# A change to a kernel

A Trainium2 kernel in raw Bass. Each change is traced through the code before it is run; then its result is given, and at the end why.

## The inputs

From the reference program:

~~~python
D_MODEL = 1024
BATCH = 1
SEQ = 512
DEPTH = 1
MEM_LEN = 256
D_MIX = D_MODEL
HEAD_DIM = 64
SG_WIDTH = D_MIX // 2
SG_GROUPS = SG_WIDTH // HEAD_DIM
SG_CHUNK = 128
NSA_WIDTH = D_MIX - SG_WIDTH
NSA_HEADS = NSA_WIDTH // HEAD_DIM
NSA_KV_HEADS = 2
NSA_GROUP = NSA_HEADS // NSA_KV_HEADS
KV_WIDTH = NSA_KV_HEADS * HEAD_DIM
N_BRANCH = 3
CMP_BLOCK = 32
CMP_STRIDE = 16
CMP_HIDDEN = 256
SLC_BLOCK = 64
SLC_TOPK = 16
WINDOW = 512
Q_BLOCK = 128
FORCE_SCORE = 1e4
IN_COLS = 2 * SG_WIDTH + NSA_WIDTH + 6 * KV_WIDTH + NSA_HEADS * N_BRANCH
MEM_HEADS = 4
MEM_HEAD_DIM = 128
D_FF = 4 * D_MODEL
EPS = 1e-6
DEPTH_2 = 2
CTX_LEN = 256
GRID_W = 64
BLOCK = 128
WINDOW_2 = 128
ROPE_BASE = 10000.0
NEG_INF = -1e30
H_A = 8
HKV_A = 2
G_A = H_A // HKV_A
HD_A = 64
SCALE_A = HD_A ** -0.5
H_B = 8
Q_LORA = 384
KV_LORA = 256
NOPE_B = 64
ROPE_B = 32
V_B = 64
SCALE_B = (NOPE_B + ROPE_B) ** -0.5
W_C = 512
CONV_K = 3
W_BRANCH = 512
D_IN = sum(IN_SIZES)
_drawn_inputs = setup_inputs
def setup_inputs(seed=0):
    out = dict(first_inputs(seed))
    for name, value in second_inputs(seed + 1).items():
        if name != "x":
            out[name + "_2"] = value
    return out
def setup_inputs(seed=0):
    import zlib
    import numpy as np
    out = dict(_drawn_inputs(seed))
    spreads = {}
    factors = {'sg_ln_g': 3.626,
     'sg_ln_b': 8.0,
     'q_norm_g': 4.827,
     'k_norm_g': 4.498,
     'cmp_b1': 4.65,
     'cmp_b2': 2.822,
     'norm_mem_g': 8.0,
     'mem_kv_norm_g': 8.0,
     'mem_q_norm_g': 8.0,
     'mem_k_norm_g': 8.0,
     'ctx_2': 3.513,
     'b_mod_2': 5.667,
     'g_post_2': 4.857,
     'sink_2': 8.0,
     'g_qa_2': 8.0,
     'w_qb_2': 3.324,
     'g_kva_2': 8.0}
    for name, (base, spread) in spreads.items():
        noise = np.random.default_rng([zlib.crc32(name.encode()), seed]).standard_normal(out[name].shape)
        drawn = base * np.exp(spread * noise) if base else spread * noise
        out[name] = jnp.asarray(drawn.astype(out[name].dtype))
    for name, factor in factors.items():
        out[name] = (out[name] * factor).astype(out[name].dtype)
    return out
~~~

## The kernel

This version passes the check below. Parts that the changes do not touch are left out, as marked.

~~~python
from contextlib import ExitStack
from dataclasses import dataclass
from typing import Any, Callable
import numpy as np
import concourse.bass as bass
from concourse import mybir
F32 = mybir.dt.float32
F32R = mybir.dt.float32r
BF16 = mybir.dt.bfloat16
ACT = mybir.ActivationFunctionType
ALU = mybir.AluOpType
AX = mybir.AxisListType
EPS = 1e-6
NEG = -1e30
NX = 512
NC = 256
NT = NX + NC
# ... lines 18 to 34 left out
class Marks:
    def __init__(self, nc, scope, known):
        self.nc, self.scope, self.known = nc, scope, known
# ... lines 38 to 42 left out
    def done(self, name, *key):
        assert (name, *key) not in self.table, (name, key)
        home = HOME.get(name, name)
        self.count[home] = self.count.get(home, 0) + 1
        self.table[(name, *key)] = self.count[home]
        return self.sem(home), 1
    def landed(self, name, *key):
        self.count[name] = self.count.get(name, 0) + 16
        self.table[(name, *key)] = self.count[name]
        return self.sem(name), 16
    def at(self, name, *key):
        return self.sem(HOME.get(name, name)), self.known[(name, *key)] if self.known else 1
# ... lines 55 to 62 left out
        before, self.free[i] = self.free[i], freed
# ... lines 64 to 70 left out
class Block:
# ... lines 72 to 84 left out
    def of(self, W):
# ... lines 86 to 99 left out
    owner, order, half, at, open_ = [(0, None)] * 8, 0, 0, 0, False
# ... lines 101 to 131 left out
    rows, at = {}, [0, 0, 0]
# ... lines 133 to 144 left out
def const_arrays():
# ... lines 146 to 160 left out
    rb = np.zeros((128, 96))
# ... lines 162 to 191 left out
def weight_blocks(I, C):
# ... lines 193 to 215 left out
    W = I["w_in"][0]
# ... lines 217 to 248 left out
    at = 12
# ... lines 250 to 262 left out
    for l in range(2):
        W = I["w_in_2"][l]
# ... lines 265 to 307 left out
def build(nc, I, C, out, known):
    ctx = ExitStack()
    with ctx:
        marks = Marks(nc, ctx, known and known["marks"])
        done, landed, at = marks.done, marks.landed, marks.at
        rings = {name: Ring(n, known and known[name]) for name, n in
                 (("ps", 4), ("sa", 4), ("sd", 3), ("rb", 2), ("rs", 4), ("sx", 2))}
        ps, sa, sd, rb, rs, sx = rings.values()
# ... lines 316 to 318 left out
        of = {}
# ... lines 320 to 327 left out
        def sb(name, *shape, dt=F32, scope=ctx):
            return scope.enter_context(nc.sbuf_tensor(name, list(shape), dt))
        HH, HL = sb("HH", 128, 8, NT, dt=F32R), sb("HL", 128, 8, NT, dt=F32R)
# ... lines 331 to 337 left out
        SA = [sb(f"SA{i}", 128, NT) for i in range(4)]
# ... lines 339 to 346 left out
        SD = [sb(f"SD{i}", 128, NT) for i in range(3)]
        with ExitStack() as sk:
            KVLl = sb("KVLl", 128, 2, NT, dt=F32R, scope=sk)
        RB = [sb(f"RB{i}", 128, NT) for i in range(2)]
        RS, GX = sb("RS", 128, 5, 8), sb("GX", 128, 8)
        HS, ST, TL = sb("HS", 128, 8), sb("ST", 128, 64, 4), sb("TL", 128, 1)
        MOD, GM = sb("MOD", 128, 2, 24, 2), sb("GM", 128, 2, 2, 8, 2)
        QN, SK, LS, EP = sb("QN", 128, 8), sb("SK", 128, 16), sb("LS", 128, 3, 4), sb("EP", 128, 1)
        XD = nc.dram_tensor("xd", (128, 8 * NT), F32, kind="Internal").ap().rearrange("p (f t) -> p f t", t=NT)
# ... lines 356 to 421 left out
                    SL[i, g] = sb(f"SL{i}{g}", 128, 2, NT // 2, dt=F32R, scope=sy)
                for i in range(1, 5):
                    for g in range(2):
                        SH[i, g] = sb(f"SH{i}{g}", 128, 2, NT // 2, dt=F32R, scope=sy)
                U2 = sb("U2", 128, NT // 2, scope=sy)
        with ExitStack() as s2:
# ... lines 428 to 433 stand in the diff
            return CM[0:n, c:c + w]
        def cb(name):
            c, w = CONST_AT[name]
            return CB[:, c:c + w]
        def vec(name, i=0, r0=0, r1=128):
            r = rows[name] + i
            return VC[r0:r1, r // 128, r % 128:r % 128 + 1]
        def P(*key):
            return PS[ps[key]]
        def hx(n):
            return lambda k: (HH[:, k, 0:n], HL[:, k, 0:n])
        def place(W, u):
            return W[u.slot // 4][:, 2 * (u.slot % 4):2 * (u.slot % 4) + 2, :].rearrange("p a (b c) -> p (a b) c", c=128)
        def quarter(b, k, c):
            return WB[b.n % NW][:, k:k + 4, c:c + 128]
# ... lines 449 to 454 stand in the diff
            if in_sums(name):
                return P(name, j).rearrange("p (e c) -> p e c", c=512)[:, :, 0:n // 2]
            return P(name, j)[:, 0:n]
        def beside(name, ap):
            return ap.rearrange("p (e c) -> p e c", e=2) if in_sums(name) else ap
# ... lines 460 to 467 left out
        def steps_of(name, part, tick):
            b = of[name][part]
# ... lines 470 to 529 left out
        def a_units(l):
            units = []
            for p in range(4):
                for n in range(nts[l] // 128):
                    kvh = p // 2
                    for h in (2 * p, 2 * p + 1):
# ... lines 536 to 542 left out
                        wl = 0
                        if n < 4:
                            b0, b1 = max(0, n - 1), min(4, n + 2)
                            wl = (b1 - b0) * 128
# ... lines 547 to 628 left out
        def tensor_program(pe):
            def slot(key, *freed):
                i, before = ps.take(key if isinstance(key, tuple) else (key,), *freed)
                for m in before:
                    pe.wait_ge(*at(*m))
                return PS[i]
            def whole(b):
                pe.wait_ge(*at("wl", b.s))
                return WH[homes[b.s][0]], WL[homes[b.s][0]]
# ... lines 638 to 640 left out
            def plain(name, part, x, n, freed, ready=None):
                b = of[name][part]
                for c in range(2):
                    j = 2 * part + c
                    D = slot((name, j), *freed(j))
                    for i in range(b.kt // 4):
                        u = b.u0 + c * (b.kt // 4) + i
                        wh, wl = unit_of(u)
                        for k in range(4):
# ... lines 650 to 652 left out
                            xh, xl = x(4 * i + k)
# ... lines 654 to 660 left out
            def sums(name, part, h, freed, ready=None):
# ... lines 662 to 669 left out
                def product(i, D, x, add=False, needs=None):
                    wh, wl = unit_of(b.u0 + i)
                    for k in range(4):
                        if needs is not None and ready is not None and k % 2 == 0:
                            pe.wait_ge(*at("suml", *ready, needs, k // 2))
                        xh, xl = x(k)
# ... lines 676 to 692 left out
            def linear(name, x, width, freed, ready=None, parts=None, pace=0, after=None, cut=0):
                for b in of[name] if parts is None else [of[name][p] for p in parts]:
                    for c in range(0, b.cols, 128):
# ... lines 696 to 700 left out
                        if c == 0:
                            wh, wl = whole(b)
                        for k in range(b.kt):
# ... lines 704 to 708 left out
                            xh, xl = x(k)
# ... lines 710 to 720 left out
            def linear_pair(name, x, n, freed, ready):
                b = of[name][0]
                Ds = [slot((name, j), *freed(j)) for j in range(2)]
                wh, wl = whole(b)
                for k in range(b.kt):
                    for r in ready(k):
                        pe.wait_ge(*at(*r))
                    xh, xl = x(k)
# ... lines 729 to 737 left out
            def linear_tok(b, x, ready, ntok, *freed, pace=0):
                D = slot((b.name, b.part), *freed)
                wh, wl = whole(b)
                for i in range(ntok):
                    for k in range(8):
# ... lines 743 to 746 left out
                        xh, xl = (a[:, i * 128:(i + 1) * 128] for a in x(k))
                        to = D[:, i * 256:(i + 1) * 256]
# ... lines 749 to 764 left out
            def add_columns(D, c0, n, src, first, last):
                for c in range(n // 128):
                    t = pe.matmul(D[:, c0 + c:c0 + c + 1], src[:, c * 128:(c + 1) * 128], cm("ones")[:, 0:1],
                                  start=first and c == 0, stop=last,
                                  skip_group_check=True)
                return t
            def sum_columns_late(N, nf, n, *freed):
                D = slot(("norm", N), *freed)
                pe.wait_ge(*at("nadd", N, nf - 2))
                add_columns(D, 0, n, RB[rb[N]], True, False)
                pe.wait_ge(*at("sq", N, nf - 1))
                add_columns(D, 0, n, SA[sa[N, nf - 1]], False, True).then_inc(*done("nsum", N))
            def spread_columns(N, n):
                pe.wait_ge(*at("nrec", N))
                for c in range(n // 128):
                    t = pe.matmul(P("norm", N)[:, c * 128:(c + 1) * 128], RS[:, rs[N], c:c + 1].to_broadcast([128, 128]), cm("ident"),
                                  start=True, stop=True)
                t.then_inc(*done("nbc", N))
# ... lines 783 to 922 left out
            def mod_step(i):
# ... lines 924 to 928 left out
                W = loaded(b)
# ... lines 930 to 981 left out
            def hidden(kv):
                D = slot(("cmph", kv), ("hpre", kv))
                pe.wait_ge(*at("fb", kv))
                for u in range(2):
                    W = loaded(of[f"cw{kv}"][u])
# ... lines 987 to 990 left out
            def second(kv):
# ... lines 992 to 1001 left out
                W = loaded(of[f"cx{kv}"][0])
# ... lines 1003 to 1104 left out
            for l in range(2):
# ... lines 1106 to 1124 left out
                pe.matmul(D[0:96, 0:512], cm("rotB")[0:96, :], KL[0:96, 0:512], start=True, stop=True).then_inc(*done("rot", l, "k"))
                for half in range(2):
                    ps.order = [0, 1, 2, 3]
                    b = of[f"wqb{l}"][half]
                    wh, wl = (b.of(w) for w in whole(b))
# ... lines 1130 to 1144 left out
                    wh, wl = (b.of(w) for w in whole(b))
                    for p in range(2):
# ... lines 1147 to 1157 left out
                        for i in (2 * p, 2 * p + 1):
                            D = rope((half, i), ("rt", l, half, i))
                            pe.wait_ge(*at("qbc", l, half, i))
                            pe.matmul(D[0:96, 0:512], cm("rotB")[0:96, :], QB[0:96, i, 0:512], start=True, stop=True).then_inc(*done("rot", l, half, i))
                    for g in range(2):
                        D = slot(("vb", l, half, g), ("vb", l, half, g))
                        for i in range(3):
                            to, tok = D[:, i * 256:(i + 1) * 256], slice((3 * g + i) * 128, (3 * g + i + 1) * 128)
                            for k in range(2):
                                pe.matmul(to, KVLh[:, k, tok], wh[:, 2 + k, :], start=k == 0, stop=False)
                                pe.matmul(to, KVLh[:, k, tok], wl[:, 2 + k, :], start=False, stop=False)
                                t = pe.matmul(to, KVLl[:, k, tok], wh[:, 2 + k, :], start=False, stop=k == 1)
# ... lines 1170 to 1184 left out
                def turn_tile(j):
# ... lines 1186 to 1188 left out
                    pe.matmul(D[:, 0:512], cm("rotA"), SA[sa[src]][:, 0:512], start=True, stop=True).then_inc(*done("rot", l, *key))
# ... lines 1190 to 1196 left out
                for i, _ in enumerate(linear(f"kq{l}", hx(NT), lambda j: nt if 0 < j < 5 else NT,
                                             lambda j: [("kar", l) if j == 0 else ("tokc", f"va{l}") if j == 5 else ("qar", l, j - 1)], pace=4)):
                    if i % 2 and i > 1:
                        turn_tile(i // 2 - 1)
                attend(att[f"a{l}"], values())
                merge(0)
# ... lines 1203 to 1239 stand in the diff
                for m in before:
                    act.wait_ge(*at(*m))
                return bufs[i]
            def split_hi(s):
                b = split[s]
                if homes[s][1]:
                    act.wait_ge(*at(*homes[s][1]))
                act.wait_ge(*at(f"w{b.n % NW}", b.n))
                act.activation(b.of(WH[homes[s][0]]), b.of(WB[b.n % NW]), ACT.Copy).then_inc(*done("wh", s))
            def unit_hi(n):
                u = ring_units[n]
                b = u.b
                if u.kind in ("T1", "T3", "T4"):
                    act.wait_ge(*at("ts", n))
                    act.activation(place(WH, u), place(WT, u), ACT.Copy).then_inc(*done("wuh", n))
                else:
# ... lines 1256 to 1261 left out
                    act.activation(place(WH, u), quarter(b, u.k, u.c), ACT.Copy).then_inc(*done("wuh", n))
# ... lines 1263 to 1270 left out
            def sums_of(name, part, h):
                n = of[name][part].u0
# ... lines 1273 to 1277 left out
                act.activation(U2[:, 0:h], banks(name, part, h)[0], ACT.Copy).then_inc(*done("u1", name, part))
# ... lines 1279 to 1282 left out
            def sum_high(l, b, i, h):
                for g in range(2):
                    act.wait_ge(*at("sum", l, b, i, g))
                    act.activation(SH[i, g][:, :, 0:h], SF[i, g][:, :, 0:h], ACT.Copy).then_inc(*done("sumh", l, b, i, g))
            def begin(name, part=0):
                for s in lead[of[name][part].n]:
                    split_hi(s)
            def sq(N, f, src, ready, freed=None, k1=128, last=None):
# ... lines 1291 to 1300 left out
                act.activation(D[0:k1, 0:n], src, ACT.Square).then_inc(*done("sq", N, f))
            def root(N, n, size, freed=None):
                w = n // 128
                D = RS[:, rs.pin(N, 4)[0], :] if N == "x" else taken(rs, [RS[:, i, :] for i in range(4)], N, ("nbc", N))
                act.wait_ge(*at("nsum", N))
                act.activation(D[:, 0:w], P("norm", N)[:, 0:w], ACT.Sqrt, bias=EP[:, 0:1], scale=1.0 / size).then_inc(*done("nroot", N))
            def root_wide(N, n, size):
                act.wait_ge(*at("nsum", N))
                act.activation(RB[rb[N]][:, 0:n], P("norm", N)[:, 0:n], ACT.Sqrt, bias=EP[:, 0:1], scale=1.0 / size).then_inc(*done("nroot", N))
            def hi(N, f, dst, shift=None):
                n = dst.shape[-1]
                act.wait_ge(*at("hn", N, f))
                src = SD[sd["hn", N, f]][:, 0:n]
                if shift is None:
                    act.activation(dst, src, ACT.Copy).then_inc(*done("hh", N, f))
                else:
                    act.activation(dst, src, ACT.Identity, bias=shift).then_inc(*done("hh", N, f))
            def to_tok(name, j, m, n):
                D = taken(sa, SA, ("tok", name), ("tr", "tok", name))
                src = name if name == "gt" else {"v": "kv" + name[1:], "va": "kq" + name[2:]}[name.rstrip("01")]
                act.wait_ge(*at("lin", src, j))
                act.activation(D[0:m, 0:n], P(src, j)[0:m, 0:n], ACT.Copy).then_inc(*done("tokc", name))
            def modr(i):
# ... lines 1324 to 1326 left out
                act.activation(D[:, 0:256], P("mod", i)[:, 0:256], ACT.Copy).then_inc(*done("modr", i))
            def attend(A, after_put=None, fill=()):
                fill = iter(fill)
                for s in range(A.n + 4):
                    u = s - 3
                    if 0 <= u < A.n:
                        parts = A.units[u]["parts"]
                        for g in range(0, len(parts), 4):
                            if A.turn[u, g // 4] % 2 == 0:
# ... lines 1336 to 1339 left out
                                act.activation(A.PT[u % 3][0:w, c:e], A.T(u, g // 4)[0:w, 0:e - c], ACT.Copy).then_inc(*done("pt_a", A.name, u, g // 4))
                    if s < A.n:
# ... lines 1342 to 1351 left out
                        act.activation(Pb[:, p0:p1], A.S(s)[:, lo:w], ACT.Exp, bias=nm, accum_out=rsum,
                                       scale=1.0 if un["factor"] is None else un["factor"]).then_inc(*done("ex", A.name, s))
                    if 0 <= s - 4 < A.n and (s - 4) % A.pair == A.pair - 1:
                        w = (s - 4) // A.pair
                        un = A.units[w * A.pair]
                        if un["last"]:
                            act.wait_ge(*at("pv", A.name, w))
                            dst = after_put(*un["put"])
                            act.activation(dst, A.O(w)[:, 0:128], ACT.Copy).then_inc(*done("ohh" if A.name == "mem" else "put", *(() if A.name == "mem" else (A.name,)), *un["put"]))
                    next(fill, None)
                drain(fill)
            def attend_pairs(A, after_put, fill):
                fill = iter(fill)
                for s in range(A.steps + 3):
                    if s < A.steps:
                        for u in (2 * s, 2 * s + 1):
# ... lines 1368 to 1371 left out
                            act.activation(A.pb(u)[:, lo:w], A.S(u)[:, lo:w], ACT.Exp, bias=A.stat(u, 0), accum_out=A.stat(u, 1)).then_inc(*done("ex", A.name, u))
# ... lines 1373 to 1450 left out
            def second(kv):
# ... lines 1452 to 1460 left out
                for jh in range(2):
                    act.activation(hid[:, jh, :], P("cmpt", kv)[:, jh * 64:jh * 64 + 62], ACT.Gelu_apprx_tanh,
                                   bias=vec("cmp_b1", 2 * kv + jh)).then_inc(*done("hid", kv, jh))
# ... lines 1464 to 1613 left out
            for l in range(2):
# ... lines 1615 to 1686 left out
                def m_high(j):
                    act.wait_ge(*at("macc", 2, l, j))
                    act.activation(HH[:, j, 0:nt], M[:, j, 0:nt], ACT.Copy).then_inc(*done("mh", l, j))
                def merge(b):
                    z, g, w, h = f"z{b}{l}", f"g{b}{l}", f"b{b}{l}", nt // 2
                    def zt(j):
                        D = taken(sa, SA, ("z", b, l, j), ("yl", b, l, j))
                        act.wait_ge(*at(*made[z, j]))
                        act.activation(beside(z, D[:, 0:nt]), result(z, j, nt), ACT.Tanh, scale=0.5).then_inc(*done("zt", b, l, j))
                    def yh(j):
                        act.wait_ge(*at("zy", b, l, j))
                        act.activation(YH[:, j, 0:nt], SA[sa["z", b, l, j]][:, 0:nt], ACT.Copy).then_inc(*done("yh", b, l, j))
                    def gate(j):
                        D = taken(sa, SA, ("g", b, l, j), ("mm" if b == 1 else "macc", b, l, j))
                        act.wait_ge(*at(*made[g, j]))
                        act.activation(beside(g, D[:, 0:nt]), result(g, j, nt), ACT.Tanh, scale=0.5).then_inc(*done("gate", b, l, j))
# ... lines 1703 to 1773 left out
                act.dma_start(RPa[:, :, :], C["crope_a"]).then_inc(*landed("rpa", l))
# ... lines 1775 to 1779 left out
                def q_in(j):
                    D = taken(sa, SA, ("qa", l, j), ("ql", l, 2 * j + 1))
                    act.wait_ge(*at("lin", f"kq{l}", j + 1))
                    act.activation(D[:, 0:nt], P(f"kq{l}", j + 1)[:, 0:nt], ACT.Copy, scale=SC_A).then_inc(*done("qar", l, j))
                begin(f"kq{l}")
                KR = taken(sa, SA, ("ka", l), ("kl2", l, 1))
                act.wait_ge(*at("lin", f"kq{l}", 0))
                act.activation(KR[:, :], P(f"kq{l}", 0)[:, 0:NT], ACT.Copy).then_inc(*done("kar", l))
                q_in(0)
                act.wait_ge(*at("kra", l))
                for kvh in range(2):
                    for half in range(2):
                        t = act.activation(KAh[64 * half:64 * half + 64, kvh, :], KR[64 * kvh:64 * kvh + 64, :], ACT.Copy)
# ... lines 1793 to 1804 left out
                def values():
                    yield
                    yield
                    act.wait_ge(*at("tr", "tok", f"va{l}"))
                    act.activation(VA[:, :, :], P("tok", f"va{l}")[:, 0:NT].rearrange("p (a b) -> p a b", b=128), ACT.Copy).then_inc(*done("va", l))
# ... lines 1810 to 1817 left out
                def outputs():
                    for j in range(4):
# ... lines 1820 to 1822 left out
                        for src, o, n, s_ in pieces(f"cc{l}", j, segs[l], nt):
                            t = act.activation(ZP[:, j, o + 1 + 2 * s_:o + 1 + 2 * s_ + n], src, ACT.Copy)
                        t.then_inc(*done("cc_", l, j))
                together(weights(), outputs())
                merge(2)
                m_high(6)
# ... lines 1829 to 1837 stand in the diff
                    act.wait_ge(*at("lin", N, j))
                    D = taken(rb, RB, N, ("nsum", N)) if j == 0 else taken(sa, SA, (N, j), ("nsum", N) if j == 7 else ("nadd", N, j))
                    act.activation(D[:, 0:nt], P(N, j)[:, 0:nt], ACT.Square, scale=0.5).then_inc(*done("sq", N, j))
                    for o, n, s_ in segs[l]:
                        t = act.activation(OT[:, j, o:o + n], P(N, j)[:, o:o + n], ACT.Copy, scale=GM[:, l, 1, j, s_:s_ + 1])
                    t.then_inc(*done("ot_a", l, j))
                    if l == 0:
                        D = AC[1] if j == 0 else taken(sa, SA, ("oo", j), ("nsum", "h1") if j == 7 else ("nadd", "oo", j))
# ... lines 1846 to 1860 stand in the diff
                for m in before:
                    dve.wait_ge(*at(*m))
                return SD[i]
            def begin(name, part=0):
                for s in lead[of[name][part].n]:
                    split_lo(s)
            def split_lo(s):
                b = split[s]
                dve.wait_ge(*at("wh", s))
                i = homes[s][0]
                dve.tensor_tensor(b.of(WL[i]), b.of(WB[b.n % NW]), b.of(WH[i]).bitcast(F32), ALU.subtract).then_inc(*done("wl", s))
# ... lines 1872 to 1945 left out
            def inverse(N, w):
                dve.wait_ge(*at("nroot", N))
                dve.reciprocal(RS[:, rs[N], 0:w], RS[:, rs[N], 0:w]).then_inc(*done("nrec", N))
            def inverse_wide(N, n):
                dve.wait_ge(*at("nroot", N))
                dve.reciprocal(RB[rb[N]][:, 0:n], RB[rb[N]][:, 0:n]).then_inc(*done("nrec", N))
# ... lines 1952 to 1960 left out
            def scaled_by(N, f, src, gain, rstd):
                n = src.shape[-1]
                D = taken(("hn", N, f), ("hh", N, f), low(N, f))
                dve.scalar_tensor_tensor(D[:, 0:n], src, gain, rstd, ALU.mult, ALU.mult).then_inc(*done("hn", N, f))
            def norm_parts(N, nf, n, src, gain, h0=0):
                inverse(N, n // 128)
                dve.wait_ge(*at("nbc", N))
# ... lines 1968 to 2164 left out
            def blocks_of(kv):
                for h in range(2):
                    for e in range(2):
                        src = kcraw[h * 64:h * 64 + 64, kv, :].rearrange("p (n j e) -> p n j e", e=2, j=8)
                        for hh in range(2):
                            to = Fb[e * 64:e * 64 + 64, 8 * hh:8 * hh + 8, h * 31:h * 31 + 31]
# ... lines 2171 to 2342 left out
                dve.scalar_tensor_tensor(qM[:, j, :], qM[:, j, :], gq2, P("norm", N)[:, 0:512], ALU.mult, ALU.mult
                                         ).then_inc(*done("qmm", j))
# ... lines 2345 to 2418 left out
            for l in range(2):
# ... lines 2420 to 2423 left out
                    dve.tensor_tensor(OT[:, f, :], OT[:, f, :], P("norm", "o0")[:, 0:NT], ALU.mult).then_inc(*done("on", 0, f))
# ... lines 2425 to 2427 left out
                        dve.tensor_copy(HS[:, c:c + w], P("norm", N)[:, 0:w]).then_inc(*done("hsum", N))
# ... lines 2429 to 2440 left out
                        dve.scalar_tensor_tensor(HL[:, f, o:o + n], SD[sd["hn", f"h{l}", f]][:, o:o + n], MOD[:, l, f, s_:s_ + 1],
                                                 HH[:, f, o:o + n].bitcast(F32), ALU.add, ALU.subtract).then_inc(*done("hl_d", N, f))
# ... lines 2443 to 2485 left out
                def whole(q, g):
                    return M[:, 2 * q + g, :].rearrange("p (k c) -> p k c", k=2)[:, :, 0:h]
# ... lines 2488 to 2536 left out
                    dve.tensor_tensor(HL[:, j, 0:nt], M[:, j, 0:nt], HH[:, j, 0:nt].bitcast(F32), ALU.subtract).then_inc(*done("ml_d", l, j))
# ... lines 2538 to 2707 left out
                m_low(7)
                N = f"o{l}"
                def cross(f):
                    D = AC[0] if f == 0 else taken(("cross", f), ("nsum", "h1") if f == 7 else ("cross", f, "sum"))
                    dve.wait_ge(*at("ot_a", l, f))
                    dve.tensor_tensor(D[:, 0:nt], XTc[:, f, 0:nt], OT[:, f, 0:nt], ALU.mult).then_inc(*done("cross", f))
# ... lines 2714 to 2750 stand in the diff
                pool.wait_ge(*at("sq", N, f))
                if f > 1:
                    pool.wait_ge(*at("nadd", N, f - 1))
                pool.tensor_tensor(acc, acc, SA[sa[N, f]][0:k1, 0:n], ALU.add).then_inc(*done("nadd", N, f))
            def low_half(N, f, lo, hi):
                n = lo.shape[-1]
                pool.wait_ge(*at("hh", N, f))
                pool.tensor_tensor(lo, SD[sd["hn", N, f]][:, 0:n], hi.bitcast(F32), ALU.subtract).then_inc(*done("hl_p", N, f))
            def norm(N, nf, n, h0=0):
                for f in range(1, nf):
                    add_sq(N, f, n)
                for f in range(0, nf, 2):
                    low_half(N, f, HL[:, h0 + f, 0:n], HH[:, h0 + f, 0:n])
            def attend(A, fill=()):
                fill = iter(fill)
                for s in range(A.n + 4):
                    u = s - 1
                    if 0 <= u < A.n and u % 2:
# ... lines 2769 to 2776 left out
                        if un["rowmask"]:
                            t.then_inc(*done("scp", A.name, u))
                            pool.wait_ge(*at("scp", A.name, u))
                            t = pool.tensor_scalar(Pb, Pb, cm("rowmask"), None, ALU.mult)
# ... lines 2781 to 2857 left out
            for g in range(4):
                for j in range(8):
                    pool.wait_ge(*at("fh", g, j))
                    pool.tensor_tensor(FL[:, j, :], SD[sd["f", g, j]][:, 0:512], FH[:, j, :].bitcast(F32), ALU.subtract).then_inc(*done("fl", g, j))
                    if g == 1 and j:
                        add_sq("h0c", j, NC)
            for f in range(1, 7):
                add_sq("h0x", f, NX)
            def residual(l, f, nt):
                pool.wait_ge(*at("on", l, f))
                pool.tensor_tensor(XTc[:, f, 0:nt], XTc[:, f, 0:nt], OT[:, f, 0:nt], ALU.add).then_inc(*done("xt_p", l, f))
            for l in range(2):
                nt = nts[l]
                for f in (0, 1):
                    if l == 1:
                        residual(0, f, NT)
                for f in range(8):
                    if l == 1 and f < 6:
                        residual(0, f + 2, NT)
                    if f in LOW_IN_POOL:
                        pool.wait_ge(*at("hh", f"h{l}", f))
                        pool.tensor_tensor(HL[:, f, :], SD[sd["hn", f"h{l}", f]][:, :], HH[:, f, :].bitcast(F32), ALU.subtract
                                           ).then_inc(*done("hl_p", f"h{l}", f))
                for f in (1, 2):
                    add_sq(f"qn{l}", f, nt)
                add_sq(f"kvn{l}", 1, NT)
# ... lines 2884 to 2892 left out
                def m_low(j):
                    pool.wait_ge(*at("mh", l, j))
                    pool.tensor_tensor(HL[:, j, 0:nt], M[:, j, 0:nt], HH[:, j, 0:nt].bitcast(F32), ALU.subtract).then_inc(*done("ml_p", l, j))
                def merge(b):
                    for j in range(4):
                        pool.wait_ge(*at("yh", b, l, j))
                        pool.tensor_tensor(YL[:, j, 0:nt], SA[sa["z", b, l, j]][:, 0:nt], YH[:, j, 0:nt].bitcast(F32), ALU.subtract
                                           ).then_inc(*done("yl", b, l, j))
                    if b != 1:
                        for j in range(8):
                            if b == 2 and j == 6:
                                for k in (0, 2, 4):
                                    m_low(k)
                            pool.wait_ge(*at("mm", b, l, j))
                            pool.tensor_tensor(M[:, j, 0:nt], M[:, j, 0:nt], SA[sa["g", b, l, j]][:, 0:nt], ALU.add).then_inc(*done("macc", b, l, j))
                merge(1)
                attend(att[f"a{l}"])
# ... lines 2910 to 2922 stand in the diff
                    sp.dma_start(dst, src).then_inc(*landed(f"w{b.n % NW}", b.n))
            sp.dma_start(CM[:, :], C["cmain"]).then_inc(*landed("cm"))
            sp.dma_start(gmix[:, :], I["norm_mix_g"].rearrange("a (r c) -> (a r) c", c=128)).then_inc(*landed("gmix"))
            load(blocks[0])
            rest = [(stage_b[:, :], C["cbf"])]
            def vrow(name, src, n, c0=0, c1=128):
# ... lines 2929 to 2945 left out
            for i, (dst, src) in enumerate(rest):
                if i == 1:
                    sp.wait_ge(*at("set", "stage"))
                sp.dma_start(dst, src).then_inc(*landed("consts", *([] if i == len(rest) - 1 else [i])))
            for b in blocks[1:]:
                if b.n >= NW:
                    before = blocks[b.n - NW]
                    if before.ring == "sums":
                        sp.wait_ge(*at("c22", before.name, before.part))
                        sp.wait_ge(*at("wul", before.u0 + 5))
                    elif before.ring:
                        sp.wait_ge(*at("wul", before.u0 + before.units - 1))
                    elif before.split:
                        sp.wait_ge(*at("wl", before.s))
# ... lines 2960 to 2968 stand in the diff
        block = ctx.enter_context(nc.Block())
        @block.sync
        def _(e):
            sync_program(e)
        @block.gpsimd
        def _(e):
# ... lines 2975 to 2991 left out
    arrays, I, C = {}, {}, {}
# ... lines 2993 to 2995 left out
        I[name] = nc.dram_tensor(f"in_{name}_dram", a.shape, mybir.dt.from_np(a.dtype), kind="ExternalInput").ap()
# ... lines 2997 to 3007 left out
    arrays, I, C, out = declare(nc, inputs)
# ... lines 3009 to 3011 left out
~~~

## The check

Each version is built for the chip and then run in the instruction-level simulator with its race detector on. The run must end, and the outputs must be finite and agree with the reference within bounds. A version can fail by a data race, a semaphore race, a deadlock, NaN or inf, wrong values, a read of memory that it has not written, or a refusal by the build. The simulator fills memory that was never written with NaN and refuses most reads of bytes that still belong to an earlier tile.

## Change 1, to the kernel above

~~~diff
--- before.py
+++ after.py
@@ -428,6 +428,9 @@
             XTc, OT = sb("XTc", 128, 8, NT, scope=s2), sb("OT", 128, 8, NT, scope=s2)
             ot = sb("ot", 128, 4, 1024, scope=s2)
             AC, QS = [sb(f"AC{i}", 128, NT, scope=s2) for i in range(2)], sb("QS", 128, 8, scope=s2)
+            GP, OS, OB = sb("GP", 128, 1024, scope=s2), sb("OS", 128, 4, 4, scope=s2), sb("OB", 128, 4, scope=s2)
+            SQ = sb("SQ", 128, 256, scope=s2)
+            OG = OT[:, :, :].rearrange("p f t -> p (f t)")[:, 0:4096].rearrange("p (i c) -> p i c", c=1024)
         rows, _ = vec_layout()
         def cm(name, n=128):
             c, w = CONST_AT[name]
@@ -449,6 +452,10 @@
         def banks(name, p, h):
             one, two = P(name, 2 * p + 1), P(name, 2 * p)
             return one[:, 0:h], one[:, 512:512 + h], two[:, 0:h], two[:, 512:512 + h]
+        def of_tokens(p, i):
+            return ("lin", "o1", 2 * p + 1) if i == 3 else ("lin", "o1", "tokens", p, i)
+        def tokens(p, i):
+            return P("o1", "tokens", p, i // 2)[:, 512 * (i % 2):512 * (i % 2) + 256]
         def in_sums(name):
             return of[name][0].ring == "sums"
         def result(name, j, n):
@@ -1203,37 +1210,51 @@
                 for name in ("cc", "uc", "bc"):
                     x_blocks(f"{name}{l}", (0, 1), lambda j: [(f"{name}_", l, j)])
                 merge(2)
+                if l == 1:
+                    break
                 linear_pair(f"o{l}", hx(nt), nt, lambda j: [("ot_a", l, j)], lambda k: [("ml_d" if k % 2 else "ml_p", l, k)])
                 drain(linear(f"o{l}", hx(nt), nt, lambda j: [("ot_a", l, j)], parts=[1, 2, 3]))
                 N = f"o{l}"
-                if l == 1:
-                    sum_columns_late(N, 8, nt, ("on", l, 7))
-                    spread_columns(N, nt)
-                else:
-                    D = slot(("norm", N), ("on", l, 7))
-                    pe.wait_ge(*at("nadd", N, 6))
-                    add_columns(D, 0, nt, RB[rb[N]], True, False)
-                    E = slot(("norm", "h1"), ("hn", "h1x", 7), ("hn", "h1c", 7))
-                    pe.wait_ge(*at("nadd", "oo", 6))
-                    add_columns(E, 0, nt, AC[1], True, False)
-                    pe.wait_ge(*at("cross", 6, "sum"))
-                    add_columns(E, 6, nt, AC[0], False, False)
-                    pe.wait_ge(*at("sq", N, 7))
-                    add_columns(D, 0, nt, SA[sa[N, 7]], False, True).then_inc(*done("nsum", N))
-                    pe.wait_ge(*at("cross", 7))
-                    add_columns(E, 6, nt, SD[sd["cross", 7]], False, True)
-                    pe.wait_ge(*at("sq", "oo", 7))
-                    add_columns(E, 0, nt, SA[sa["oo", 7]], False, True).then_inc(*done("nsum", "h1"))
-                    spread_columns(N, nt)
-                    spread_columns("h1", nt)
-            for h in range(2):
-                for i in range(4):
-                    D = slot(("out", h, i), ("out_a" if i % 2 or h == 0 else "out_d", h, i))
-                    for f in range(4):
-                        if i == 0:
-                            pe.wait_ge(*at("xt_d" if f == 3 else "xt_p", 1, 4 * h + f))
-                        t = pe.transpose(D[:, f * 128:(f + 1) * 128], XTc[:, 4 * h + f, i * 128:(i + 1) * 128], cm("ident"))
-                    t.then_inc(*done("tr", "out", h, i))
+                D = slot(("norm", N), ("on", l, 7))
+                pe.wait_ge(*at("nadd", N, 6))
+                add_columns(D, 0, nt, RB[rb[N]], True, False)
+                E = slot(("norm", "h1"), ("hn", "h1x", 7), ("hn", "h1c", 7))
+                pe.wait_ge(*at("nadd", "oo", 6))
+                add_columns(E, 0, nt, AC[1], True, False)
+                pe.wait_ge(*at("cross", 6, "sum"))
+                add_columns(E, 6, nt, AC[0], False, False)
+                pe.wait_ge(*at("sq", N, 7))
+                add_columns(D, 0, nt, SA[sa[N, 7]], False, True).then_inc(*done("nsum", N))
+                pe.wait_ge(*at("cross", 7))
+                add_columns(E, 6, nt, SD[sd["cross", 7]], False, True)
+                pe.wait_ge(*at("sq", "oo", 7))
+                add_columns(E, 0, nt, SA[sa["oo", 7]], False, True).then_inc(*done("nsum", "h1"))
+                spread_columns(N, nt)
+                spread_columns("h1", nt)
+            D = slot("gp", ("gp",))
+            pe.wait_ge(*at("modm"))
+            for j in range(8):
+                t = pe.matmul(D[:, j * 128:(j + 1) * 128], GM[:, 1, 1, j, 0:1].to_broadcast([128, 128]), cm("ident"), start=True, stop=True)
+            t.then_inc(*done("tr", "gp"))
+            for p, b in enumerate(of["o1"]):
+                Ds = [slot(("o1", "tokens", p, q), *[(m, p, i) for i in (2 * q, 2 * q + 1) for m in ("osq", "og")]) for q in range(2)]
+                wh, wl = whole(b)
+                for k, i in ([(k, i) for k in range(8) for i in range(4)] if p == 0 else [(k, i) for i in range(4) for k in range(8)]):
+                    if p + i == 0:
+                        pe.wait_ge(*at("ml_d" if k % 2 else "ml_p", 1, k))
+                    to = Ds[i // 2][:, 512 * (i % 2):512 * (i % 2) + 256]
+                    xh, xl = (H[:, k, i * 128:(i + 1) * 128] for H in (HH, HL))
+                    pe.matmul(to, xh, wh[:, k, :], start=k == 0, stop=False)
+                    pe.matmul(to, xh, wl[:, k, :], start=False, stop=False)
+                    t = pe.matmul(to, xl, wh[:, k, :], start=False, stop=k == 7)
+                    if k == 7:
+                        t.then_inc(*done(*of_tokens(p, i)))
+                for i in {1: (0, 1), 2: (2, 3)}.get(p, ()):
+                    D = slot(("xt", i), ("xtok", i))
+                    pe.wait_ge(*at("unspill", 2))
+                    for f in range(8):
+                        t = pe.transpose(D[:, f * 128:(f + 1) * 128], XTc[:, f, i * 128:(i + 1) * 128], cm("ident"))
+                    t.then_inc(*done("tr", "xt", i))
         def scalar_program(act):
             def taken(ring, bufs, key, *freed):
                 i, before = ring.take(key, *freed)
@@ -1829,9 +1850,12 @@
                 m_high(7)
                 act.wait_ge(*at("ml_p", l, 6))
                 act.wait_ge(*at("ml_d", l, 7))
-                act.dma_start(XTc[:, :, :], XD[:, :, :]).then_inc(*landed("unspill", l + 1))
+                n = NX if l else NT
+                act.dma_start(XTc[:, :, 0:n], XD[:, :, 0:n]).then_inc(*landed("unspill", l + 1))
                 N = f"o{l}"
                 act.activation(TL[:, :], EP[:, :], ACT.Sqrt)
+                if l == 1:
+                    break
                 for j in range(8):
                     if j % 2 == 0:
                         begin(f"o{l}", j // 2)
@@ -1846,15 +1870,25 @@
                         act.wait_ge(*at("ot_a", l, j))
                         act.activation(D[:, 0:nt], OT[:, j, 0:nt], ACT.Square).then_inc(*done("sq", "oo", j))
                 root(N, nt, 1024)
-                if l == 0:
-                    D = taken(rs, [RS[:, i, :] for i in range(4)], "h1", ("nbc", "h1"))
-                    act.wait_ge(*at("uv", 3))
-                    act.activation(D[:, 0:6], D[:, 0:6], ACT.Sqrt, bias=EP[:, 0:1], scale=1.0 / 1024).then_inc(*done("nroot", "h1"))
-            for h in range(2):
+                D = taken(rs, [RS[:, i, :] for i in range(4)], "h1", ("nbc", "h1"))
+                act.wait_ge(*at("uv", 3))
+                act.activation(D[:, 0:6], D[:, 0:6], ACT.Sqrt, bias=EP[:, 0:1], scale=1.0 / 1024).then_inc(*done("nroot", "h1"))
+            act.wait_ge(*at("tr", "gp"))
+            act.activation(GP[:, :], P("gp")[:, :], ACT.Copy).then_inc(*done("gp"))
+            def squares(p, i):
+                act.wait_ge(*at(*of_tokens(p, i)))
+                act.activation(SQ[:, :], tokens(p, i), ACT.Square, scale=0.5, accum_out=OS[:, i, p:p + 1]).then_inc(*done("osq", p, i))
+            for p in range(4):
+                begin("o1", p)
                 for i in range(4):
-                    if i % 2 or h == 0:
-                        act.wait_ge(*at("tr", "out", h, i))
-                        act.activation(ot[:, i, h * 512:(h + 1) * 512], P("out", h, i)[:, 0:512], ACT.Copy).then_inc(*done("out_a", h, i))
+                    squares(p, i)
+                    if p == 3:
+                        act.wait_ge(*at("osq", p, i))
+                        act.wait_ge(*at("obias", i))
+                        act.activation(OS[:, i, 3:4], OS[:, i, 3:4], ACT.Sqrt, bias=OB[:, i:i + 1], scale=1.0 / 1024).then_inc(*done("oroot", i))
+                for i in {1: (0, 1), 2: (2, 3)}.get(p, ()):
+                    act.wait_ge(*at("tr", "xt", i))
+                    act.activation(ot[:, i, :], P("xt", i)[:, :], ACT.Copy).then_inc(*done("xtok", i))
         def vector_program(dve):
             def taken(key, *freed):
                 i, before = sd.take(key, *freed)
@@ -2714,37 +2748,54 @@
                     if 0 < f < 7:
                         dve.wait_ge(*at("cross", f))
                         dve.tensor_tensor(AC[0][:, 0:nt], AC[0][:, 0:nt], D[:, 0:nt], ALU.add).then_inc(*done("cross", f, "sum"))
+                if l == 1:
+                    break
                 for j in range(8):
                     if j % 2 == 0:
                         begin(f"o{l}", j // 2)
-                    if l == 0:
-                        if j == 3:
-                            dve.wait_ge(*at("unspill", l + 1))
-                        for f in {3: (0, 1), 4: (2, 3), 5: (4, 5), 6: (6,), 7: (7,)}.get(j, ()):
-                            cross(f)
+                    if j == 3:
+                        dve.wait_ge(*at("unspill", l + 1))
+                    for f in {3: (0, 1), 4: (2, 3), 5: (4, 5), 6: (6,), 7: (7,)}.get(j, ()):
+                        cross(f)
                 inverse(N, nt // 128)
-                if l == 0:
-                    E, r, q = P("norm", "h1"), RS[:, rs[N], 0:6], QS[:, 0:6]
-                    dve.wait_ge(*at("nrec", N))
-                    dve.wait_ge(*at("nsum", "h1"))
-                    dve.tensor_tensor(q, E[:, 0:6], r, ALU.mult).then_inc(*done("uv", 0))
-                    dve.wait_ge(*at("uv", 0))
-                    dve.scalar_tensor_tensor(q, E[:, 6:12], 2.0, q, ALU.mult, ALU.add).then_inc(*done("uv", 1))
-                    dve.wait_ge(*at("uv", 1))
-                    dve.tensor_tensor(q, q, r, ALU.mult).then_inc(*done("uv", 2))
-                    dve.wait_ge(*at("uv", 2))
-                    dve.tensor_tensor(RS[:, rs["h1"], 0:6], HS[:, 0:6], q, ALU.add).then_inc(*done("uv", 3))
-                else:
-                    dve.wait_ge(*at("nbc", N))
-                    for f in range(8):
-                        dve.tensor_tensor(OT[:, f, 0:nt], OT[:, f, 0:nt], P("norm", N)[:, 0:nt], ALU.mult).then_inc(*done("on", l, f))
-                        if f % 4 == 3:
-                            dve.wait_ge(*at("on", l, f))
-                            dve.wait_ge(*at("unspill", l + 1))
-                            dve.tensor_tensor(XTc[:, f, 0:nt], XTc[:, f, 0:nt], OT[:, f, 0:nt], ALU.add).then_inc(*done("xt_d", l, f))
-            for i in (0, 2):
-                dve.wait_ge(*at("tr", "out", 1, i))
-                dve.tensor_copy(ot[:, i, 512:1024], P("out", 1, i)[:, 0:512]).then_inc(*done("out_d", 1, i))
+                E, r, q = P("norm", "h1"), RS[:, rs[N], 0:6], QS[:, 0:6]
+                dve.wait_ge(*at("nrec", N))
+                dve.wait_ge(*at("nsum", "h1"))
+                dve.tensor_tensor(q, E[:, 0:6], r, ALU.mult).then_inc(*done("uv", 0))
+                dve.wait_ge(*at("uv", 0))
+                dve.scalar_tensor_tensor(q, E[:, 6:12], 2.0, q, ALU.mult, ALU.add).then_inc(*done("uv", 1))
+                dve.wait_ge(*at("uv", 1))
+                dve.tensor_tensor(q, q, r, ALU.mult).then_inc(*done("uv", 2))
+                dve.wait_ge(*at("uv", 2))
+                dve.tensor_tensor(RS[:, rs["h1"], 0:6], HS[:, 0:6], q, ALU.add).then_inc(*done("uv", 3))
+            def gained(p, i):
+                dve.wait_ge(*at(*of_tokens(p, i)))
+                dve.tensor_tensor(OG[:, i, 256 * p:256 * p + 256], tokens(p, i), GP[:, 256 * p:256 * p + 256], ALU.mult).then_inc(*done("og", p, i))
+            def bias(i):
+                dve.wait_ge(*at("osq", 2, i))
+                dve.tensor_reduce(OB[:, i:i + 1], OS[:, i, 0:3], AX.X, ALU.add).then_inc(*done("osum", i))
+                dve.wait_ge(*at("osum", i))
+                dve.tensor_scalar(OB[:, i:i + 1], OB[:, i:i + 1], 1.0 / 1024, EPS, ALU.mult, ALU.add).then_inc(*done("obias", i))
+            def finish(i):
+                dve.wait_ge(*at("oroot", i))
+                dve.reciprocal(OB[:, i:i + 1], OS[:, i, 3:4]).then_inc(*done("orec", i))
+                dve.wait_ge(*at("orec", i))
+                dve.wait_ge(*at("og", 3, i))
+                dve.wait_ge(*at("xtok", i))
+                for h in range(2):
+                    to = ot[:, i, 512 * h:512 * h + 512]
+                    dve.scalar_tensor_tensor(to, OG[:, i, 512 * h:512 * h + 512], OB[:, i:i + 1], to, ALU.mult, ALU.add).then_inc(*done("fin", h, i))
+            for p in range(4):
+                begin("o1", p)
+                if p == 0:
+                    dve.wait_ge(*at("gp"))
+                for i in range(4):
+                    gained(p, i)
+                    if p == 2:
+                        bias(i)
+                    if p == 3 and i:
+                        finish(i - 1)
+            finish(3)
         def gpsimd_program(pool):
             def add_sq(N, f, n, k1=128, acc=None):
                 acc = (RB[rb[N]] if acc is None else acc)[0:k1, 0:n]
@@ -2910,13 +2961,12 @@
                 merge(0)
                 merge(2)
                 m_low(6)
+                if l == 1:
+                    break
                 for f in range(1, 7):
                     add_sq(f"o{l}", f, nt)
-                    if l == 0:
-                        add_sq("oo", f, nt, acc=AC[1])
+                    add_sq("oo", f, nt, acc=AC[1])
                 pool.wait_ge(*at("unspill", l + 1))
-            for f in (0, 1, 2, 4, 5, 6):
-                residual(1, f, NX)
         def sync_program(sp):
             def load(b):
                 for dst, src in b.loads(WB[b.n % NW]):
@@ -2960,9 +3010,9 @@
                     else:
                         sp.wait_ge(*at(*before.freed))
                 load(b)
-            for h in range(2):
-                for i in range(4):
-                    sp.wait_ge(*at("out_a" if i % 2 or h == 0 else "out_d", h, i))
+            for i in range(4):
+                for h in range(2):
+                    sp.wait_ge(*at("fin", h, i))
                     sp.dma_start(out[0, i * 128:(i + 1) * 128, h * 512:(h + 1) * 512], ot[:, i, h * 512:(h + 1) * 512]
                                  ).then_inc(*landed("out", h, i))
             sp.wait_ge(*at("out", 1, 3))
~~~

### Trace

1. Hunks in order.
 - s2 scope: adds GP [128,1024], OS [128,4,4], OB [128,4], SQ [128,256], and OG, a view of the first 4096 elements per partition of OT.
 - Helpers `of_tokens` (semaphore key) and `tokens` (256 columns of one half of a PS slot).
 - TensorE: l=1 leaves the loop before the o1 projection. After the loop come a gain broadcast into slot "gp", a token-major o1 into two slots per part, and transposes of XTc into slots ("xt", i).
 - ScalarE: unspill of only 512 columns at l=1, break, copy of GP, `squares`, roots, `xtok` copies.
 - VectorE: break, `gained`, `bias`, `finish`.
 - GpSimd: break, residual(1) removed. Sync: output waits move to "fin".

2. PSUM placement. `tokens(p, i)` is slot i//2, columns 512*(i%2) to +256. `banks` already splits a slot at 512, so i=0..3 fall in four separate banks. In part 0 the order is (k=0,i=0..3), (k=1,i=0..3), up to k=7, so four groups are open at once. Could one group's `start=k == 0` clear another's bits? On the Trainium skill's PSUM page the clear covers one 2 KiB bank, and each bank holds one group, so no. Parts 1 to 3 finish one i at a time.

3. Slot cycle, taking four slots in rotation (the Ring body is left out): gp=0, part 0=1,2, part 1=3,0, xt0=1, xt1=2, part 2=3,0, xt2=1, xt3=2, part 3=3,0. Part 1 q=1 waits "gp". xt0 waits osq and og of (0,0),(0,1). Part 2 waits osq and og of part 1; xt2 waits xtok 0. The freed list is `for i in (2 * q, 2 * q + 1) for m in ("osq", "og")`, so both readers of both tiles are named. A slot is never overwritten under a reader.

4. Deadlock, across queues. ScalarE: gp, begin 0, squares(0,0..3), begin 1, squares(1,*), xtok 0,1, begin 2, squares(2,*), xtok 2,3, begin 3, squares(3,*). TensorE part 1 waits "wl" from begin 0, which comes before squares(0,0). The transposes xt0 and xt1 come before TensorE's `whole` of part 2, and begin 2 follows their copies, so neither side waits on the other's later work. VectorE at p=2 waits osq(2,i). ScalarE at p=3 waits obias(i), produced in VectorE's p=2 trip. VectorE's finish(0) follows gained(3,1) and waits oroot 0, which ScalarE issues before squares(3,1). finish(3) waits oroot 3. No cycle.

5. Semaphore values. "lin" increments per part: tokens,p,0; tokens,p,1; tokens,p,2; then ("lin","o1",2p+1) for i=3. In part 0 the k=7 trips run i=0..3; in later parts i is outer. The i=3 completion is the last matmul of its part, so a weight-home wait on the old odd key still means the whole block was read. The homes table is left out. "fin" rises (0,0),(1,0),(0,1) and so on, and sync waits i outer, h inner: the same order. The last output DMA is h=1,i=3, and the final wait on ("out",1,3) is the full count, 8*16=128.

6. Do removed increments leave waits behind? ("on",1,*), xt_d, xt_p at l=1, out_a, out_d and nsum o1 are gone. Their waits shown included the norm slot, residual(1,*), the old transposes and sync's loop, all removed too. At l=0, ot_a, cross, nadd and uv keep both sides. GpSimd at l=1 still issues m_low(6) before its break.

7. Arithmetic. The gain matmul has a stationary operand constant along its columns, GM[k], and the identity moving: D[m,n]=GM[n], every row the gain vector for j. The old code scaled P by GM[:,1,1,j,0] and squared with scale 0.5; `squares` keeps 0.5 and `gained` multiplies by GP. The sum is OS columns 0..2 divided by 1024 plus EPS, then sqrt(OS3/1024 + OB): the old root. `finish` computes OG*(1/root)+ot, where ot holds transposed XTc. Same value as before.

8. First reads. GP: read by VectorE after "gp". OS[:, i, 0:3]: osq(2,i) implies (0,i),(1,i) on the same count. OB: obias before ScalarE's read, and the reciprocal overwrites it only after oroot. OG halves span parts 0 to 3, and og(3,i) is later than all of them. ot: xtok(i). XTc: transposes read columns 0:512 only, which the shortened unspill fills, behind "unspill" 2. "modm" has no printed producer, and neither do the GM writes; those lines are left out.

9. Aliasing. s2 lies after scope sy closes, so s2 buffers may sit on SH/SL/U2 bytes. Could GP, OG or ot be written while merge(2) still reads those? ScalarE waits `ml_p` 6 and `ml_d` 7 before this point; ml_d 7 follows mh 7, hence macc(2,1,7), hence the last products. TensorE reads blocks in order before its gp matmuls. VectorE's OG writes follow "gp". OT's last old readers, residual(0) on GpSimd, precede ml_p 6 on that engine. Closed.

10. ScalarE and VectorE share a wait: both `squares(p, i)` and `gained(p, i)` start on `of_tokens(p, i)`, with nothing between them, and both read one bank. The Trainium skill's PSUM page counts reads against reads by two engines in one bank and quadrant as a collision on the chip. No bytes are written by either, so values and byte ordering are untouched. Whether the check treats two reads as a conflict is not shown by the printed lines; this stays open as the main risk.

11. SQ is rewritten by back-to-back squares with no wait. Only ScalarE touches it, nothing reads it, and the skill calls that queue strict FIFO.

12. Legality. `gained` has one PSUM input and one SBUF input. `finish` is all SBUF, partitions starting at 0. Activation with accum_out appears in `attend`, and Sqrt with a [128,1] bias in `root`. ScalarE and VectorE PSUM reads are fp32. The moving operand is 256 wide. Added space is 4096+64+16+1024=5200 bytes per partition; the total cannot be formed from the printed lines. Nine semaphore names are added and about three dropped; that total is also unseen.

13. Weighing. Waits, counts, slots and values all close. Nothing certain to fail was met. The riskiest new access is the pair of same-bank reads in step 10; reuse of that slot is closed by the freed list naming both "osq" and "og". Space comes next. The forecast is a pass, with a bank conflict as the likeliest alternative.

Verdict before the run: it passes the check (chance of passing: 72 in 100).

### Result

The version failed with a data race.

~~~text
PsumBankConflict: PSUM bank conflict (core 0): Activation READ(PS1) and the earlier DVE READ(PS1) both use PSUM bank 2, partitions 0-31, and nothing orders them: the earlier instruction is DVE instruction #2587 and engine Activation is only synchronized with DVE instructions through #2585.
Prior Instruction I-11217 : DVE TensorTensor wait:S[s_lin]>=140 out=[dt.float32@OT_set:[[6144, 128], [1, 256]]] in=[dt.float32@PS1_set:[[1024, 128], [1, 256]], dt.float32@GP_set:[[1024, 128], [1, 256]]] op=AluOpType.mult  update:S[s_og]++1
Current Instruction I-5568 : ACT Activation wait:S[s_lin]>=140 out=[dt.float32@SQ_set:[[256, 128], [1, 256]], dt.float32@OS_set:[[16, 128], [1, 1]]] in=[dt.float32@PS1_set:[[1024, 128], [1, 256]], 0, 0.5, 0] func=ActivationFunctionType.Square  update:S[s_osq]++1
~~~

## Why change 1 failed

Another version passed the same check. Against the failing version:

~~~diff
--- before.py
+++ after.py
@@ -429,7 +429,7 @@
             ot = sb("ot", 128, 4, 1024, scope=s2)
             AC, QS = [sb(f"AC{i}", 128, NT, scope=s2) for i in range(2)], sb("QS", 128, 8, scope=s2)
             GP, OS, OB = sb("GP", 128, 1024, scope=s2), sb("OS", 128, 4, 4, scope=s2), sb("OB", 128, 4, scope=s2)
-            SQ = sb("SQ", 128, 256, scope=s2)
+            SQ = sb("SQ", 128, 4, 256, scope=s2)
             OG = OT[:, :, :].rearrange("p f t -> p (f t)")[:, 0:4096].rearrange("p (i c) -> p i c", c=1024)
         rows, _ = vec_layout()
         def cm(name, n=128):
@@ -1877,7 +1877,9 @@
             act.activation(GP[:, :], P("gp")[:, :], ACT.Copy).then_inc(*done("gp"))
             def squares(p, i):
                 act.wait_ge(*at(*of_tokens(p, i)))
-                act.activation(SQ[:, :], tokens(p, i), ACT.Square, scale=0.5, accum_out=OS[:, i, p:p + 1]).then_inc(*done("osq", p, i))
+                if p:
+                    act.wait_ge(*at("osq", p - 1, i))
+                act.activation(SQ[:, i, :], tokens(p, i), ACT.Square, scale=0.5, accum_out=OS[:, i, p:p + 1]).then_inc(*done("osq", p, i))
             for p in range(4):
                 begin("o1", p)
                 for i in range(4):
@@ -2769,7 +2771,7 @@
                 dve.wait_ge(*at("uv", 2))
                 dve.tensor_tensor(RS[:, rs["h1"], 0:6], HS[:, 0:6], q, ALU.add).then_inc(*done("uv", 3))
             def gained(p, i):
-                dve.wait_ge(*at(*of_tokens(p, i)))
+                dve.wait_ge(*at("osq", p, i))
                 dve.tensor_tensor(OG[:, i, 256 * p:256 * p + 256], tokens(p, i), GP[:, 256 * p:256 * p + 256], ALU.mult).then_inc(*done("og", p, i))
             def bias(i):
                 dve.wait_ge(*at("osq", 2, i))
~~~

ScalarE's `squares(p, i)` and VectorE's `gained(p, i)` both begin with `wait_ge(*at(*of_tokens(p, i)))` and both read `tokens(p, i)`. One matmul completion releases both, and nothing orders one against the other. The message prints no offsets, but it fits the trip p=0, i=0 in step 3's slot order: each instruction carries `wait:S[s_lin]>=140` and reads the first 256 columns of PS1, bank 2. The DVE read is #2587, while Activation is synchronized with DVE only through #2585.

The deciding rule is on the Trainium skill's PSUM page and in the message: two engines may not touch one bank and quadrant at once, reads against reads included. Overlap in bank and quadrant is what counts, not whether bytes change.

Hunk 3 removes the fault with `dve.wait_ge(*at("osq", p, i))`. VectorE now reads after ScalarE's square completes, so this is a cure. Hunks 1 and 2 deal with the rewriting of SQ, a fault that the message does not report.

A chip could return wrong values where the two reads overlap in time: with streams made to overlap, the page reports ScalarE-read with VectorE-read raising `PSUM_COLLISION` on 20 of 20 executes, and colliding readers mostly getting wrong data.

In the kernel before the change the printed readers of the projection's banks, `Square` and `ot_a`, were both on ScalarE; VectorE read the separate `P("norm", N)`.

The trace in hindsight. Step 10 went wrong in its close. It found the exact pair, "both read one bank", and cited the page that calls such reads a collision, then excused it with "No bytes are written by either" and left open whether the check counts it. Its "values and byte ordering are untouched" is wrong by that same page, where colliding readers mostly get wrong data. The check section names a data race among the ways to fail, and the page includes reads against reads. The two identical `of_tokens` waits, with no `osq` wait in `gained`, decided the case before the run.

Step 13's "Waits, counts, slots and values all close" contradicts step 10's open risk.

Step 3 speaks only of slot reuse; its "both readers of both tiles are named" protects the next writer, not the two readers from each other.

Step 11 closed the rewriting of SQ on a strict FIFO queue. The passing version gives each i its own SQ row and waits for `osq` of p-1; whether the single SQ would have been refused is not run.

To carry over. When a change gives one PSUM tile a second reader on another engine, look for a wait between the two readers themselves; a shared wait on the producing matmul leaves them free to collide in the bank, even though neither writes it.
